# A change to a kernel

A Trainium2 kernel in raw Bass. Each change is traced through the code before it is run; then its result is given, and at the end why.

## The inputs

From the reference program:

~~~python
D_MODEL = 1024
BATCH = 1
SEQ = 2048
DEPTH = 2
MIX_WIDTH = D_MODEL
POOL_WINDOWS = (2, 4, 8, 16)
POOL_WIDTH = MIX_WIDTH // 2
POOL_GROUP = POOL_WIDTH // len(POOL_WINDOWS)
HGRN_WIDTH = MIX_WIDTH - POOL_WIDTH
HGRN_EXPAND = 128
HGRN_HEADS = HGRN_WIDTH // HGRN_EXPAND
HGRN_HEAD_I = HGRN_WIDTH // HGRN_HEADS
HGRN_FDIM = HGRN_HEADS * HGRN_EXPAND
HGRN_CHUNK = 64
EVEN_IN = POOL_WIDTH + 2 * HGRN_FDIM + HGRN_WIDTH + MIX_WIDTH
RWKV_HEAD = 64
RWKV_HEADS = MIX_WIDTH // RWKV_HEAD
DECAY_LORA = 64
ICL_LORA = 64
VALUE_LORA = 32
N_EVEN = (DEPTH + 1) // 2
N_ODD = DEPTH // 2
NORM_EPS = 1e-6
LNX_EPS = 64e-5
F32 = jnp.float32
kernel_name = "hybrid_pool_hgrn2_rwkv7_adaln"
_drawn_inputs = setup_inputs
def setup_inputs(seed: int = 0) -> dict:
    key = jax.random.key(seed)
    ks = iter(jax.random.split(key, 32))
    def nrm(shape, scale):
        return scale * jax.random.normal(next(ks), shape, F32)
    D, W = D_MODEL, MIX_WIDTH
    return {
        "x": nrm((BATCH, SEQ, D), 1.0),
        "c": nrm((BATCH, D), 1.0),
        "ada_w": nrm((DEPTH, D, 3 * D), D ** -0.5),
        "ada_b": nrm((DEPTH, 3 * D), 0.01),
        "pre_g": 1.0 + nrm((DEPTH, D), 0.05),
        "post_g": 1.0 + nrm((DEPTH, D), 0.05),
        "ev_w_in": nrm((N_EVEN, D, EVEN_IN), D ** -0.5),
        "ev_w_out": nrm((N_EVEN, W, D), W ** -0.5),
        "pool_w": nrm((N_EVEN, len(POOL_WINDOWS), POOL_GROUP, POOL_GROUP), POOL_GROUP ** -0.5),
        "pool_scale": 1.0 + nrm((N_EVEN, POOL_WIDTH), 0.1),
        "hgrn_lb_logits": nrm((N_EVEN, HGRN_FDIM), 0.5),
        "hgrn_onorm_g": 1.0 + nrm((N_EVEN, HGRN_WIDTH), 0.05),
        "rw_mu": jax.random.uniform(next(ks), (N_ODD, 6, D), F32),
        "rw_w_rkvz": nrm((N_ODD, 4, D, W), D ** -0.5),
        "rw_w0": jax.random.uniform(next(ks), (N_ODD, W), F32, -5.0, 0.0),
        "rw_w1": nrm((N_ODD, D, DECAY_LORA), D ** -0.5),
        "rw_w2": nrm((N_ODD, DECAY_LORA, W), 0.1 * DECAY_LORA ** -0.5),
        "rw_a0": nrm((N_ODD, W), 0.1),
        "rw_a1": nrm((N_ODD, D, ICL_LORA), D ** -0.5),
        "rw_a2": nrm((N_ODD, ICL_LORA, W), 0.1 * ICL_LORA ** -0.5),
        "rw_k_k": 0.85 + nrm((N_ODD, W), 0.05),
        "rw_k_a": 1.0 + nrm((N_ODD, W), 0.05),
        "rw_r_k": nrm((N_ODD, RWKV_HEADS, RWKV_HEAD), 0.1),
        "rw_lnx_g": 1.0 + nrm((N_ODD, W), 0.05),
        "rw_lnx_b": nrm((N_ODD, W), 0.01),
        "rw_w_out": nrm((N_ODD, W, D), W ** -0.5),
        "rw_v0": nrm((N_ODD - 1, W), 0.1),
        "rw_v1": nrm((N_ODD - 1, D, VALUE_LORA), D ** -0.5),
        "rw_v2": nrm((N_ODD - 1, VALUE_LORA, W), 0.1 * VALUE_LORA ** -0.5),
    }
def setup_inputs(seed=0):
    import zlib
    import numpy as np
    out = dict(_drawn_inputs(seed))
    spreads = {}
    factors = {'ada_b': 2.941,
     'rw_w1': 7.691,
     'rw_w2': 8.0,
     'rw_a0': 2.972,
     'rw_lnx_g': 3.032,
     'rw_lnx_b': 8.0}
    for name, (base, spread) in spreads.items():
        noise = np.random.default_rng([zlib.crc32(name.encode()), seed]).standard_normal(out[name].shape)
        drawn = base * np.exp(spread * noise) if base else spread * noise
        out[name] = jnp.asarray(drawn.astype(out[name].dtype))
    for name, factor in factors.items():
        out[name] = (out[name] * factor).astype(out[name].dtype)
    return out
~~~

## The kernel

This version passes the check below. Parts that the changes do not touch are left out, as marked.

~~~python
from contextlib import ExitStack
import concourse.bass as bass
import concourse.mybir as mybir
from concourse.alu_op_type import AluOpType as ALU
ACT = mybir.ActivationFunctionType
F32 = mybir.dt.float32
I32 = mybir.dt.int32
U8 = mybir.dt.uint8
ds = bass.ds
P = 128
D = 1024
KC = D // P
SEQ = 2048
TB = 512
JT = TB // P
HG = 4
RP = 8
NP = 6
# ... lines 19 to 25 left out
GROUPS = [(0, 1), (2,), (3,)]
# ... lines 27 to 42 left out
SLOTS = 8
# ... lines 44 to 49 left out
ROWS_A = {"ada_b": 0, "pre_g": 48, "c": 64, "pool_scale": 72, "onorm": 76, "lb": 80}
N_A = 84
# ... lines 52 to 86 left out
class Own:
    def __init__(self, eng, sem):
        self.eng, self.sem, self.n = eng, sem, 0
# ... lines 90 to 93 left out
    def wait(self, n=None):
        self.eng.wait_ge(self.sem, self.n if n is None else n)
    def restart(self):
        if self.n:
            self.wait()
            self.eng.sem_clear(self.sem)
            self.n = 0
def build(nc, io, n_blocks=SEQ // TB):
    ctx = ExitStack()
    with ctx:
        def sb(name, shape, dt=F32):
            return ctx.enter_context(nc.sbuf_tensor(name, shape, dt))
        bank = [ctx.enter_context(nc.psum_tensor(f"bank{i}", [P, 512], F32)) for i in range(8)]
        MS, XB, UZ, YB = bank[4], bank[5], bank[6], bank[7]
        OB = bank[5]
        LV = [bank[6], bank[7]]
# ... lines 110 to 112 left out
        xres = arena[:, 0:4096].rearrange("p (j d) -> p j d", j=JT)
        hT = arena[:, 4096:8200].rearrange("p (k t) -> p k t", k=KC)
        xm = sb("xm", [P, 4 * KC * TB])
        yT = sb("yT", [P, KC * TB])
        yTv = yT[:, :].rearrange("p (k t) -> p k t", k=KC)
        wring_h = sb("wring", [P, SLOTS * 1024 + 8])
        wring = wring_h[:, 0:SLOTS * 1024].rearrange("p (s n) -> p s n", s=SLOTS)
        h_in = wring_h[:, 4096:4096 + KC * (TB + 1)].rearrange("p (k t) -> p k t", k=KC)
        gpost1 = sb("gpost1", [P, D])
# ... lines 122 to 131 left out
        g1 = sb("g1", [P, 2, KC])
        shift = sb("shift", [P, 2, KC])
# ... lines 134 to 140 left out
        stat = sb("stat", [P, 3, 12])
# ... lines 142 to 159 left out
        reset128, poolw, Scur, ones = aview(TB), aview(128), aview(128), aview(128)
# ... lines 161 to 164 left out
        gpost = [aview(D), gpost1[:, :]]
        h1T = aview(KC * (TB + 1)).rearrange("p (k t) -> p k t", k=KC)
        PA, cond, invwin, hlast = aview(N_A), aview(KC), aview(HG), aview(KC)
# ... lines 168 to 172 left out
        XS = 8192
# ... lines 174 to 192 left out
        r_kn = r_k
        r_ec = [rview(NCH) for _ in range(2)]
        r_x1, r_t = rview(D), rview(TB)
        assert rpos[0] <= ARENA, rpos[0]
# ... lines 197 to 213 stand in the diff
        mx_a mx lo_in lo_r b0_ready b0_free b1_ready b1_free ms_ready ms_free w2_free
        r_ksq r_tbm r_rs r_scan r_dec k_used r_rk r_arbk v_tr v_tok bk_tr bkt sc_ready sc_free
        h_rst x_set q_set y0 iq_ready iq ixy_ready ixy ch_x ch_xs ch_yv ch_u ch_us ch_z ch_m ch_pm y_ready y_sb r_sig r_var r_done""".split()
        S = {n: ctx.enter_context(nc.semaphore(n)) for n in names}
        su_ada = [ctx.enter_context(nc.semaphore(f"su_ada{i}")) for i in range(4)]
        x_in = [ctx.enter_context(nc.semaphore(f"x_in{j}")) for j in range(JT)]
        x_pre = [ctx.enter_context(nc.semaphore(f"x_pre{j}")) for j in range(JT)]
        x_out = [ctx.enter_context(nc.semaphore(f"x_out{j}")) for j in range(JT)]
        r_save = [ctx.enter_context(nc.semaphore(f"r_save{j}")) for j in range(JT)]
        w_in = [ctx.enter_context(nc.semaphore(f"w_in{s}")) for s in range(SLOTS)]
        w_used = [ctx.enter_context(nc.semaphore(f"w_used{s}")) for s in range(SLOTS)]
        block = ctx.enter_context(nc.Block())
        x_v = io["x"].rearrange("o (n j p) d -> (o n) p j d", j=JT, p=P)
        out_v = io["out"].rearrange("o (n j p) d -> (o n) p j d", j=JT, p=P)
        w_in_v = io["ev_w_in"][0].rearrange("(k p) (s g e) -> s g p k e", p=P, s=NP, g=HG)
        w_out_v = [io["ev_w_out"][0].rearrange("(k p) n -> k p n", p=P),
                   io["rw_w_out"][0].rearrange("(k p) n -> k p n", p=P)]
        rkvz_v = io["rw_w_rkvz"][0].rearrange("m (k p) (g e) -> m g p k e", p=P, g=RP)
# ... lines 232 to 235 left out
        MIX_TO = [2, 3, 2, 3, 0, 1]
# ... lines 237 to 253 left out
        def _(sp):
            n_rows = 0
            for src, at, dst in (
                    [(io["ada_b"].rearrange("l (r c) -> (l r) c", c=P), ROWS_A["ada_b"], rowsA),
                     (io["pre_g"].rearrange("l (r c) -> (l r) c", c=P), ROWS_A["pre_g"], rowsA),
                     (io["c"].rearrange("l (r c) -> (l r) c", c=P), ROWS_A["c"], rowsA),
                     (io["pool_scale"].rearrange("l (r c) -> (l r) c", c=P), ROWS_A["pool_scale"], rowsA),
                     (io["hgrn_onorm_g"].rearrange("l (r c) -> (l r) c", c=P), ROWS_A["onorm"], rowsA),
                     (io["hgrn_lb_logits"].rearrange("l (r c) -> (l r) c", c=P), ROWS_A["lb"], rowsA)]
                    + [(io[n].rearrange("l (r c) -> (l r) c", c=P), ROWS_B[m], rowsB) for n, m in
                       [("rw_w0", "w0"), ("rw_a0", "a0"), ("rw_k_k", "k_k"), ("rw_k_a", "k_a"),
                        ("rw_lnx_g", "lnx_g"), ("rw_lnx_b", "lnx_b")]]
                    + [(io["rw_r_k"].rearrange("l (r x) c -> (l r) (x c)", x=2), ROWS_B["r_k"], rowsB),
                       (io["rw_mu"].rearrange("l m (r c) -> (l m r) c", c=P), ROWS_B["mu"], rowsB)]):
# ... lines 268 to 283 stand in the diff
            def slot_k(slot):
# ... lines 285 to 290 stand in the diff
            def save_input(b):
                sp.wait_ge(S["n_ev_act"], (norm_at(b, 1) + 1) * 4)
                sp.wait_ge(S["h1"], b + 1)
                sp.dma_start(h1_mem[b:b + 1][0], h1T.rearrange("p k t -> p (k t)")).then_inc(S["h1_save"], 16)
# ... lines 295 to 297 left out
            def gates(v):
                if v < NU:
                    sp.wait_ge(S["w2_free"], 1 + v)
                    for i, n in enumerate(("rw_w2", "rw_a2")):
                        sp.dma_start(w2a2[64 * i:64 * i + 64, v % 2, :], io[n][0, :, ds(v % RP * P, P)]).then_inc(S["w2_in"], 16)
            def small_weights(B):
                sp.wait_ge(w_used[LORA_SLOT], 1 + use(LORA_SLOT, "lo", B))
                for i, n in enumerate(("rw_w1", "rw_a1")):
                    sp.dma_start(slot_k(LORA_SLOT)[:, :, 64 * i:64 * i + 64],
                                 io[n][0].rearrange("(k p) e -> p k e", p=P)).then_inc(w_in[LORA_SLOT] if i else S["lo_in"], 16)
            def layer_input(B):
                for s in range(4, 8):
                    sp.wait_ge(w_used[s], 1 + use(s, "h", B))
                sp.wait_ge(S["h1_save"], 16 * (B + 1))
                for i in range(4):
# ... lines 313 to 321 stand in the diff
                for j in range(JT):
                    sp.dma_start(xres[:, j, :], x_v[b:b + 1][0][:, j, :]).then_inc(x_in[j], 16)
                group_weights(b, 2)
                group_weights(b, 3)
# ... lines 326 to 329 left out
                for j in range(JT):
# ... lines 331 to 336 left out
                    sp.wait_ge(S["ob"], b * 8 + 2 * (j + 1))
                    sp.dma_start(resid[b:b + 1][0][:, j * D:(j + 1) * D], xres[:, j, :]).then_inc(r_save[j], 16)
# ... lines 339 to 341 left out
            def old_rows(b, j):
                sp.wait_ge(x_out[j - 1] if j else x_out[JT - 1], 16 * (b + 1 if j else b) + 16)
                sp.wait_ge(r_save[j], 16 * (b + 1))
                sp.dma_start(r_x1, resid[b:b + 1][0][:, j * D:(j + 1) * D]).then_inc(S["r_load"], 16)
            def new_rows(b, j):
                sp.wait_ge(S["ob"], 8 * n_blocks + 8 * b + 2 * (j + 1))
                sp.dma_start(out_v[b:b + 1][0][:, j, :], r_x1).then_inc(x_out[j], 16)
# ... lines 349 to 389 left out
            for j in range(JT):
                sp.wait_ge(x_out[j], (n_blocks + 1) * 16)
        @block.tensor
        def _(pe):
            pe.wait_ge(S["su_iota"], 6)
            pe.wait_ge(S["su_rows"], 14 * 16)
# ... lines 396 to 421 stand in the diff
                U, q = b * HG + g, g % 2
                for n in range(n0, n1):
                    i, k = n // KC, n % KC
                    pj = bank[(NP * q + i) % 4]
                    if k == 0:
                        pe.wait_ge(w_in[i], (use(i, "hg", b, g) + 1) * 16)
                        pe.wait_ge(S["hp_ev"], 1 + U * NP + (i - 3 if i >= 4 else 0))
                    w = wring[:, i, :].rearrange("p (k e) -> p k e", k=KC)
# ... lines 430 to 438 left out
            def hgrn_mix(b, g):
# ... lines 440 to 444 left out
                        hgrn_proj(b, g + 1, done, n)
                    else:
                        out_begun(b, early_at(done) if done else 0, early_at(n))
                    done = n
# ... lines 449 to 454 stand in the diff
                    if n >= 2:
                        pe.wait_ge(S["h_lvc"], U * (LEVELS + 1) + n - 1)
                    for c in range(JT):
                        cc = slice(c * HC, (c + 1) * HC)
                        lhs, rhs = (h_k, h_sq) if n == 0 else (h_Z[n % 2], h_Z[n % 2])
                        mm = pe.matmul(LV[n % 2][:, cc], lhs[:, cc], rhs[:, cc], start=True, stop=True)
                    mm.then_inc(S["h_lv"], 1)
                ahead(HP_AT_POOL)
                pe.wait_ge(S["h_y"], 1 + U)
                pe.wait_ge(S["pw_in"], (U + 1) * 16)
                pe.wait_ge(S["h_pp"], U + 1)
                pe.matmul(MS[:, :], poolw[:, :], h_pp, start=True, stop=True).then_inc(S["h_po"], 1)
                ahead(HP_AT_KEYS)
                pe.wait_ge(S["h_kd"], U + 1)
                pe.wait_ge(S["h_pooled"], 1 + U + 1)
                for c in range(JT):
                    cc = slice(c * HC, (c + 1) * HC)
                    mm = pe.transpose(MS[:, cc], h_kd[:, cc], ident[:, :])
                mm.then_inc(S["h_kt"], 1)
# ... lines 474 to 479 stand in the diff
                    if c:
                        ahead(HP_AT_CHAIN + c)
                    pe.wait_ge(S["h_s"], U * (JT + 1) + c + 1)
                    pe.matmul(OB[:, cc], Scur[:, :], h_en[:, cc], start=True, stop=False)
# ... lines 484 to 486 left out
                    pe.matmul(MS[:, 0:HC], h_kdT[:, cc], h_vT[q][:, cc], start=True, stop=True).then_inc(S["h_sz"], 1)
# ... lines 488 to 490 left out
                pe.matmul(MS[:, :], ones[:, :], h_sqo, start=True, stop=True).then_inc(S["h_ss"], 1)
                ahead(NP * KC)
            def out_begun(b, e0, e1):
                for e in range(e0, e1):
                    k, n = OUT0_EARLY[e]
                    if e == 0:
                        pe.wait_ge(S["h_y"], 1 + b * HG + 2)
                        pe.wait_ge(S["hp_ev"], 1 + (b + 1) * HG * NP - 1)
                    if k == 0 and n == 3:
                        pe.wait_ge(S["hp_ev"], 1 + (b + 1) * HG * NP)
                    if (k, n) == (2, 0):
                        pe.wait_ge(S["h_y"], 1 + b * HG + 3)
# ... lines 503 to 513 left out
            def out_proj(b, l, early=True):
                if l == 0:
                    pe.wait_ge(S["h_y"], 1 + (b + 1) * HG)
                else:
                    pe.wait_ge(S["r_done"], 1 + (b + 1) * RP)
                for gi, tiles in enumerate(GROUPS):
# ... lines 520 to 528 left out
                    for k in order:
# ... lines 530 to 537 left out
                        if gi == len(GROUPS) - 1 and k != order[-1]:
                            mm.then_inc(w_used[k], 1)
# ... lines 540 to 564 left out
            def lora_up(v, i):
# ... lines 566 to 570 left out
                pe.matmul(bank[1][:, :], w2a2[r, v % 2, :], lora[r, :], start=True, stop=True).then_inc(S["b1_ready"], 1)
            def key_sum(v):
                pe.wait_ge(S["r_ksq"], v + 1)
                pe.wait_ge(S["b1_free"], turn(BANK1, "ks", v))
                pe.matmul(bank[1][:, :], blk[:, :], r_ta, start=True, stop=True).then_inc(S["b1_ready"], 1)
# ... lines 576 to 708 left out
            def period(v):
# ... lines 710 to 751 left out
                if inv:
                    project(v + 1, PROJ_Z, 0, KC)
                else:
                    pe.wait_ge(S["r_done"], 1 + v)
# ... lines 756 to 762 stand in the diff
                    pe.wait_ge(S["hp_ev"], 1 + (b * HG + 1) * NP)
                    norm_transposes(b - 1, 1)
                for g in range(HG):
                    hgrn_mix(b, g)
                out_proj(b, 0)
                if b + 1 < n_blocks:
                    hgrn_proj(b + 1, 0, 0, NP * KC)
            norm_transposes(n_blocks - 1, 1)
# ... lines 771 to 781 left out
        def _(act):
            own = Own(act, S["own_act"])
            act.wait_ge(S["su_tr"], 2)
            act.copy(PA[:, :], MS[:, 0:N_A]).then_inc(S["su_param"], 1)
            act.copy(PB[:, :], XB[:, 0:N_B]).then_inc(S["su_param"], 1)
            act.wait_ge(S["su_param"], 2)
# ... lines 788 to 794 stand in the diff
                act.activation(out, out, ACT.Exp, scale=-0.5).then_inc(ready, 1)
            def norm_squares(b, l, gi):
                for j in GROUPS[gi]:
                    if l == 0:
                        act.wait_ge(x_pre[j], (b + 1) * 16)
# ... lines 800 to 806 stand in the diff
                    .then_inc(S["n_std"], 1)
            def norm_evac(b, l):
                n = norm_at(b, l)
                if l and b:
                    act.wait_ge(S["h1_save"], b * 16)
                for k in range(0, KC, 2):
                    act.wait_ge(S["n_tr"], n * KC + k + 1)
                    act.activation((h1T if l else hT)[:, k, 1:1 + TB], bank[k % 4][:, :], ACT.Identity, bias=shift[:, l, k:k + 1],
                                   scale=g1[:, l, k:k + 1]).then_inc(S["n_ev_act"], 1)
            def hgrn_evac(b, g, i):
# ... lines 817 to 820 left out
                act.wait_ge(S["hp_ready"], U * NP + i + 1)
                act.nop().then_inc(w_used[i], 1)
                act.copy(dst, bank[(NP * q + i) % 4][:, :]).then_inc(S["hp_ev"], 1)
            def hgrn_exps(b, g):
                U, q = b * HG + g, g % 2
                act.wait_ge(S["hp_ev"], 1 + U * NP + PROJ_F + 1)
# ... lines 827 to 832 left out
            def hgrn_gates(b, g):
# ... lines 834 to 838 left out
                act.activation(h_e1, h_e1, ACT.Ln, bias=c_one).then_inc(S["h_sp"], 1)
                act.wait_ge(S["h_enc"], U + 1)
                act.activation(h_l2, h_l2, ACT.Ln, bias=c_one, scale=lb[:, g:g + 1]).then_inc(S["h_l2"], 1)
                if g:
                    hgrn_evac(b, g, PROJ_GH)
                    act.wait_ge(S["h_s"], U * (JT + 1))
                    act.wait_ge(S["h_pooled"], 1 + U)
                act.wait_ge(S["hp_ev"], 1 + (U + 1) * NP)
# ... lines 847 to 854 left out
            def hgrn_act(b, g):
# ... lines 856 to 859 left out
                act.wait_ge(S["h_y"], 1 + U)
# ... lines 861 to 876 left out
                act.copy(h_kdT, MS[:, :]).then_inc(S["h_kdT"], 1)
                ahead(4)
                act.wait_ge(S["h_o"], U + 1)
                act.activation(h_sqo, OB[:, :], ACT.Square).then_inc(S["h_osq"], 1)
# ... lines 881 to 886 left out
            def out_squares(b, l, gi):
                n0 = (l * n_blocks + b) * 8
                for j in GROUPS[gi]:
                    for n in (2 * j, 2 * j + 1):
                        act.wait_ge(S["op_ready"], n0 + n + 1)
                        if n == 7:
                            act.nop().then_inc(w_used[3 if l == 0 and b == n_blocks - 1 else 7], 1)
                        if l:
                            own.wait()
                        own(act.activation(r_t if l else xm[:, n * 512:(n + 1) * 512], bank[n][:, :], ACT.Square,
                                           accum_out=stat[:, 2, n:n + 1]))
# ... lines 898 to 902 left out
                for j in GROUPS[gi]:
                    ins = act.activation(stat[:, 1, 8 + j:9 + j], stat[:, 2, 2 * j:2 * j + 1], ACT.Sqrt,
                                         bias=stat[:, 0, 8 + j:9 + j], scale=1.0 / D)
# ... lines 906 to 998 left out
            def period_act(v):
# ... lines 1000 to 1014 left out
                if v >= 1:
                    act.wait_ge(S["b1_ready"], turn(BANK1, "var", v - 1) + 1)
                    act.copy(r_yd, bank[1][:, :]).then_inc(S["b1_free"], 1)
# ... lines 1018 to 1040 left out
                if pre:
                    act.activation(r_tb, r_tb, ACT.Exp, scale=-0.5, bias=c_ss).then_inc(S["r_rs"], 1)
# ... lines 1043 to 1062 left out
                own.restart()
            def decays(v):
                act.wait_ge(S["r_scan"], v + 1)
                act.wait_ge(S["k_used"], v + 1)
                own(act.activation(r_pv, r_cs, ACT.Exp, scale=DECAY))
                own(act.activation(r_sw, r_sw, ACT.Exp, scale=-DECAY))
                own.wait()
# ... lines 1070 to 1075 stand in the diff
                for i in range(NP):
                    hgrn_evac(b, 0, i)
                hgrn_exps(b, 0)
                if b:
                    norm_evac(b - 1, 1)
# ... lines 1081 to 1083 left out
                if b + 1 < n_blocks:
                    for gi in range(len(GROUPS)):
# ... lines 1086 to 1112 left out
            act.activation(r_tb, r_tb, ACT.Exp, scale=-0.5, bias=c_ss).then_inc(S["r_rs"], 1)
# ... lines 1114 to 1121 left out
            act.nop().then_inc(S["ms_free"], 1)
# ... lines 1123 to 1128 left out
        def _(dve):
            own = Own(dve, S["own_dve"])
            V = dve
            def step(ins):
                own(ins)
                own.wait()
            V.wait_ge(S["su_iota"], 3)
# ... lines 1136 to 1146 left out
            V.tensor_scalar(ident[:, :], m_x, 0.0, None, ALU.is_equal).then_inc(S["su_iota"], 3)
# ... lines 1148 to 1187 left out
            V.wait_ge(S["su_csig"], 1)
            step(V.tensor_tensor(cond[:, :], cond[:, :], PA[:, ROWS_A["c"]:ROWS_A["c"] + KC], ALU.mult))
            own(V.tensor_scalar(omu[:, :], PB[:, ROWS_B["mu"]:ROWS_B["mu"] + 6 * KC], -1.0, 1.0, ALU.mult, ALU.add))
            own(V.tensor_scalar(omka[:, :], PB[:, ROWS_B["k_a"]:ROWS_B["k_a"] + RP], -1.0, 1.0, ALU.mult, ALU.add))
            lg = PA[:, ROWS_A["lb"]:ROWS_A["lb"] + HG]
            V.tensor_tensor(lbv[:, 0, :], lg, lg, ALU.subtract).then_inc(S["su_lbe"], 1)
            V.wait_ge(S["su_csig"], 2)
            step(V.reciprocal(lbv[:, 2, :], lbv[:, 1, :]))
# ... lines 1196 to 1229 stand in the diff
                step(V.reciprocal(stat[:, 1, j0:j1], stat[:, 1, j0:j1]))
                for j in GROUPS[gi]:
                    if l:
# ... lines 1233 to 1238 stand in the diff
                    V.wait_ge(S["h1_save"], b * 16)
                for k in range(1, KC, 2):
                    V.wait_ge(S["n_tr"], n * KC + k + 1)
                    V.tensor_scalar((h1T if l else hT)[:, k, 1:1 + TB], bank[k % 4][:, :], g1[:, l, k:k + 1], shift[:, l, k:k + 1],
                                    ALU.mult, ALU.add).then_inc(S["n_ev_dve"], 1)
# ... lines 1244 to 1253 left out
            def hgrn_decays(b, g):
# ... lines 1255 to 1261 left out
                V.tensor_tensor_scan(h_cum, reset128[:, :], h_e1, 0.0, ALU.mult, ALU.add).then_inc(S["h_cum"], 1)
            def hgrn_output(b, g):
# ... lines 1264 to 1267 left out
                V.tensor_tensor(yTv[:, g + HG, :], h_sqo, h_sgh[q], ALU.mult).then_inc(S["h_y"], 1)
            def hgrn(b, g):
# ... lines 1270 to 1277 left out
                def scores(n):
# ... lines 1279 to 1281 left out
                    if n == 0:
                        V.tensor_tensor(sc, lv, ident[:, None, :].to_broadcast([P, JT, HC]), ALU.mult).then_inc(S["h_lvc"], 1)
# ... lines 1284 to 1311 left out
                V.tensor_tensor(dv, cv, cv[:, :, HC - 1:HC].to_broadcast([P, JT, HC]), ALU.subtract).then_inc(S["h_dk"], 1)
# ... lines 1313 to 1325 left out
                V.nop().then_inc(S["pw_free"], 1)
                V.scalar_tensor_tensor(out=yTv[:, g, :], in0=MS[:, :], scalar=PA[:, ROWS_A["pool_scale"] + g:ROWS_A["pool_scale"] + g + 1],
                                       in1=h_sgp, op0=ALU.mult, op1=ALU.mult).then_inc(S["h_pooled"], 1)
                if g + 1 < HG:
                    hgrn_clamp(b, g + 1)
                for c in range(JT):
                    V.wait_ge(S["h_sz"], U * JT + c + 1)
                    V.wait_ge(S["h_s"], U * (JT + 1) + c + 1)
                    V.scalar_tensor_tensor(out=Scur[:, :], in0=Scur[:, :], scalar=h_ec[:, c * HC + HC - 1:c * HC + HC],
                                           in1=MS[:, 0:HC], op0=ALU.mult, op1=ALU.add).then_inc(S["h_s"], 1)
# ... lines 1336 to 1358 left out
            def mix(B, kind, k0=0, k1=KC):
                for k in range(k0, k1):
                    c = ROWS_B["mu"] + MIX_MU[kind] * KC + k
                    to = xmv[MIX_TO[kind]][:, k, :]
# ... lines 1363 to 1411 left out
            def rwkv_masks(v):
# ... lines 1413 to 1429 left out
                V.nop().then_inc(S["y0"], 1)
# ... lines 1431 to 1443 left out
            def rwkv_quarter(v, x):
# ... lines 1445 to 1451 left out
                for c in range(2 * x, 2 * x + 2):
# ... lines 1453 to 1460 left out
                    V.scalar_tensor_tensor(out=M, in0=UZ[:, 0:64], scalar=r_ec[v % 2][:, c:c + 1],
                                           in1=r_pm, op0=ALU.mult, op1=ALU.add).then_inc(S["ch_m"], 1)
# ... lines 1463 to 1466 left out
            def rwkv_finish(v):
# ... lines 1468 to 1470 left out
                V.tensor_tensor(yTv[:, v % RP, :], r_y, r_z[v % 2], ALU.mult).then_inc(S["r_done"], 1)
            def rwkv_bonus(v):
                V.wait_ge(S["ms_ready"], turn(BANKM, "rk", v) + 1)
                V.wait_ge(S["b0_free"], turn(BANK0, "v", v) + 1)
                V.tensor_tensor(r_bv[v % 2], MS[:, :], r_v, ALU.mult).then_inc(S["ms_free"], 1)
            def rwkv_period(v):
# ... lines 1477 to 1514 left out
                if first:
                    mix(B, MIX_W, 5, KC)
                    mix(B, MIX_A)
                if second_:
# ... lines 1519 to 1536 stand in the diff
                    for gi in range(len(GROUPS)):
                        norm_scale(b + 1, 0, gi)
                residual(b, 0, 0)
                if b + 1 < n_blocks:
                    norm_evac(b + 1, 0)
                for gi in range(1, len(GROUPS)):
# ... lines 1543 to 1545 left out
                for gi in range(len(GROUPS)):
# ... lines 1547 to 1568 left out
        def _(gp):
            own = Own(gp, S["own_pool"])
            gp.iota(i_s, [[0, 128]], base=0, channel_multiplier=1).then_inc(S["su_iota"], 1)
            gp.iota(i_t, [[1, 128]], base=0, channel_multiplier=0).then_inc(S["su_iota"], 1)
            gp.iota(i_r, [[1, TB]], base=0, channel_multiplier=0).then_inc(S["su_iota"], 1)
            def windows(b, gg, q):
# ... lines 1575 to 1577 left out
                gp.wait_ge(S["h_pooled"], 1 + U)
                gp.wait_ge(S["hp_ev"], 1 + U * NP + PROJ_U + 1)
# ... lines 1580 to 1583 left out
                for w in range(HG):
                    o = 1 << w
                    lo = 2 * o - 1
                    ins = gp.tensor_tensor(ws[:, w, lo:528], src[:, lo:528], src[:, lo - o:528 - o], ALU.add)
# ... lines 1588 to 1590 left out
                gp.nop().then_inc(S["h_win"], 1)
# ... lines 1592 to 1595 left out
            for b in range(n_blocks):
                if b:
                    gp.wait_ge(S["h_y"], 1 + b * HG)
                for j in range(JT):
                    gp.dma_start(xm[:, XP + j * D:XP + (j + 1) * D], x_v[b:b + 1][0][:, j, :]).then_inc(x_pre[j], 16)
# ... lines 1601 to 1606 left out
            for v in range(NU):
# ... lines 1608 to 1614 left out
                gp.nop().then_inc(S["x_set"], 1)
                for k in range(1, LV_INV + 1):
                    gp.wait_ge(S["ixy_ready"], v * 2 * LV_INV + 2 * k)
                    gp.tensor_copy(r_Q[:, k % 2, :].rearrange("p (c e) -> p c e", e=64),
                                   ident64[:, None, :].to_broadcast([P, NCH, 64])).then_inc(S["q_set"], 1)
# ... lines 1620 to 1623 left out
def kernel(**inputs):
# ... lines 1625 to 1629 left out
    arrays, io = {}, {}
    for name in _INS:
        a = _np.ascontiguousarray(inputs[name])
        arrays[f"in_{name}"] = a
        io[name] = nc.dram_tensor(f"in_{name}", a.shape, _mybir.dt.from_np(a.dtype), kind="ExternalInput").ap()
    io["out"] = nc.dram_tensor("out_0", (1, SEQ, D), F32, kind="ExternalOutput").ap()
# ... lines 1636 to 1638 left out
~~~

## The check

Each version is built for the chip and then run in the instruction-level simulator with its race detector on. The run must end, and the outputs must be finite and agree with the reference within bounds. A version can fail by a data race, a semaphore race, a deadlock, NaN or inf, wrong values, a read of memory that it has not written, or a refusal by the build. The simulator fills memory that was never written with NaN and refuses most reads of bytes that still belong to an earlier tile. The race detector takes semaphore waits and drains, with what follows from them, as order. Queue order serves between TensorE's matmuls and transposes, except in the row-tile case below; on another engine it does not order a compute instruction's write after an earlier compute instruction's read, whatever the distance. It also counts as data races, when nothing orders them, two engines on one PSUM bank and 32-partition quadrant, reads included; two matmuls from different row tiles of one tiling mode into one bank and quadrant; and two Pool instructions in which different Q7 cores both read or both write the same 16 partitions, the cores being counted from each operand's start partition. A wait on an engine's compute instruction covers its earlier compute instructions. Most reads of SBUF or PSUM bytes last written under another tensor's name are refused, padding included.

## Change 1, to the kernel above

~~~diff
--- before.py
+++ after.py
@@ -197,17 +197,20 @@
         h1_mem = nc.dram_tensor("layer_input", [n_blocks, P, KC * (TB + 1)], F32, kind="Internal").ap()
         resid = nc.dram_tensor("residual_scratch", [n_blocks, P, JT * D], F32, kind="Internal").ap()
         ada_w = [xm[:, i * 3072:(i + 1) * 3072] for i in range(4)]
-        ada_acc = [wring[:, 3 * i:3 * i + 3, :].rearrange("p s n -> p (s n)") for i in range(2)]
+        ada_acc0 = yT[:, 0:3 * D]
+        ada_acc1 = [wring[:, 6, :], wring[:, 7, :], gpost1[:, :]]
+        ADA1 = [(t, k) for t in (2, 0, 1) for k in range(KC)]
         rowsA = wring[:, 3, 0:128]
         rowsB = wring[:, 3, 128:256]
         m_s, m_t, m_x, m_y = (wring[:, 4, i * 128:(i + 1) * 128] for i in range(4))
         i_s, i_t, i_x, i_y = (wring[:, 5, i * 128:(i + 1) * 128].bitcast(I32) for i in range(4))
         i_r = wring[:, 6, 0:TB].bitcast(I32)
         i_r2 = wring[:, 6, 512:1024].bitcast(I32)
-        postb = [wring[:, 7 - i, :] for i in range(2)]
+        postb0 = wring[:, 7, :]
+        adab1, postb1 = xres[:, 0, :], xres[:, 1, :]
         m_ge = wring[:, 4, 512:640]
         m_le = wring[:, 4, 640:768]
-        names = """su_rows su_post su_iota su_tr su_param su_csig su_cond su_lbe su_acc su_accd su_mm
+        names = """su_rows su_post su_iota su_tr su_param su_csig su_cond su_lbe su_accd su_mm su_fin
         su_done passed own_dve own_act own_pool r_load h1 h1_save n_std n_xn n_tr n_ev_act n_ev_dve w2_in pw_in
         pw_free hp_ready hp_ev h_sig h_gate h_sp h_en h_enc h_l2 h_lsu h_k h_cum h_ec h_dif h_e h_z h_lv h_lvc h_dk h_ek
         h_kd h_kt h_kdT h_qd h_win h_pp h_po h_pooled h_s h_sz h_o h_osq h_ss h_rn h_y op_ready op_std ob
@@ -268,16 +271,19 @@
                 sp.dma_start(dst[at:at + src.shape[0], :], src).then_inc(S["su_rows"], 16)
                 n_rows += 1
             assert n_rows == 14
-            for i in range(2 * KC):
-                if i >= 4:
-                    sp.wait_ge(S["su_accd"], i - 3)
-                sp.dma_start(ada_w[i % 4], io["ada_w"][i // KC, (i % KC) * P:(i % KC + 1) * P, :]).then_inc(su_ada[i % 4], 16)
-                if i % KC == 0:
-                    if i:
-                        sp.wait_ge(S["su_accd"], 1)
-                    sp.dma_start(postb[i // KC], io["post_g"][i // KC:i // KC + 1, :].to_broadcast([P, D])).then_inc(S["su_post"], 16)
-                    sp.dma_start(gpost[i // KC], io["ada_b"][i // KC:i // KC + 1, 2 * D:3 * D].to_broadcast([P, D])).then_inc(S["su_post"], 16)
-            sp.wait_ge(S["su_done"], 1)
+            for k in range(KC):
+                if k >= 4:
+                    sp.wait_ge(S["su_accd"], k - 3)
+                sp.dma_start(ada_w[k % 4], io["ada_w"][0, k * P:(k + 1) * P, :]).then_inc(su_ada[k % 4], 16)
+                if k == 0:
+                    sp.dma_start(postb0, io["post_g"][0:1, :].to_broadcast([P, D])).then_inc(S["su_post"], 16)
+                    sp.dma_start(gpost[0], io["ada_b"][0:1, 2 * D:3 * D].to_broadcast([P, D])).then_inc(S["su_post"], 16)
+            def ada_rows(n0, n1):
+                for n in range(n0, n1):
+                    t, k = ADA1[n]
+                    if n >= 4:
+                        sp.wait_ge(S["su_accd"], KC + n - 3)
+                    sp.dma_start(xres[:, n % 4, :], io["ada_w"][1, k * P:(k + 1) * P, t * D:(t + 1) * D]).then_inc(su_ada[n % 4], 16)
             def load(slot, what, src, dst=None):
                 sp.wait_ge(w_used[slot], 1 + use(slot, *what))
                 sp.dma_start(wring[:, slot, :] if dst is None else dst, src).then_inc(w_in[slot], 16)
@@ -285,6 +291,8 @@
                 return wring[:, slot, :].rearrange("p (k e) -> p k e", k=KC)
             def group_weights(b, g):
                 for s in range(NP):
+                    if b == 0 and g == 1:
+                        ada_rows(ADA_CUT[s], ADA_CUT[s + 1])
                     load(s, ("hg", b, g), w_in_v[PROJ_GROUP[s], g:g + 1][0], slot_k(s))
                 sp.wait_ge(S["pw_free"], 1 + b * HG + g)
                 sp.dma_start(poolw, io["pool_w"][0, g:g + 1][0]).then_inc(S["pw_in"], 16)
@@ -313,9 +321,17 @@
                     n = 2 * (TB + 1)
                     sp.dma_start(wring_h[:, 4096 + i * n:4096 + (i + 1) * n], h1_mem[B:B + 1][0][:, i * n:(i + 1) * n])\
                         .then_inc(w_in[4 + i], 16)
+            ADA_CUT = [9, 12, 15, 18, 21, 23, 24]
             group_weights(0, 0)
+            sp.wait_ge(S["n_std"], len(GROUPS))
+            ada_rows(0, ADA_CUT[0])
             for b in range(n_blocks):
                 group_weights(b, 1)
+                if b == 0:
+                    sp.wait_ge(S["su_accd"], KC + len(ADA1))
+                    sp.dma_start(postb1, io["post_g"][1:2, :].to_broadcast([P, D])).then_inc(S["su_post"], 16)
+                    sp.dma_start(adab1, io["ada_b"][1:2, 2 * D:3 * D].to_broadcast([P, D])).then_inc(S["su_post"], 16)
+                    sp.wait_ge(S["su_fin"], 2)
                 if b:
                     save_input(b - 1)
                     sp.wait_ge(S["n_tr"], (norm_at(b - 1, 1) + 1) * KC)
@@ -396,26 +412,26 @@
             pe.transpose(MS[:, 0:N_A], rowsA[0:N_A, :], ident[0:N_A, 0:N_A]).then_inc(S["su_tr"], 1)
             pe.transpose(XB[:, 0:N_B], rowsB[0:N_B, :], ident[0:N_B, 0:N_B]).then_inc(S["su_tr"], 1)
             pe.wait_ge(S["su_param"], 2)
-            for l in range(2):
-                pe.wait_ge(S["su_accd"], KC * (l + 1))
+            def ada_columns(to, acc):
                 for e in range(2 * KC):
-                    mm = pe.matmul(bank[4 + l][:, e:e + 1], ada_acc[l][:, e * P:(e + 1) * P], ones[:, 0:1], start=True, stop=True)
+                    mm = pe.matmul(to[:, e:e + 1], acc[e // KC][:, e % KC * P:(e % KC + 1) * P], ones[:, 0:1], start=True, stop=True)
                 mm.then_inc(S["su_mm"], 1)
+            def ada_gate(to, acc):
                 for e in range(2):
-                    mm = pe.matmul(bank[2 * l + e][:, :], ones[:, :], ada_acc[l][:, 2 * D + e * 512:2 * D + (e + 1) * 512],
-                                   start=True, stop=True)
+                    mm = pe.matmul(to[e][:, :], ones[:, :], acc[:, e * 512:(e + 1) * 512], start=True, stop=True)
                 mm.then_inc(S["su_mm"], 1)
-            pe.wait_ge(S["su_done"], 1)
-            def norm_transposes(b, l):
+            def norm_transposes(b, l, k0=0, k1=KC):
                 n = norm_at(b, l)
                 pe.wait_ge(S["n_xn"], n * 4 + 4)
-                for k in range(KC):
+                for k in range(k0, k1):
                     if k >= 4:
                         pe.wait_ge(S["n_ev_dve"] if k % 2 else S["n_ev_act"], n * 4 + (k - 4) // 2 + 1)
                     for j in range(JT):
                         rows = xres[:, j, :] if l else xm[:, XP + j * D:XP + (j + 1) * D]
                         mm = pe.transpose(bank[k % 4][:, j * P:(j + 1) * P], rows[:, k * P:(k + 1) * P], ident[:, :])
                     mm.then_inc(S["n_tr"], 1)
+                if k1 < KC:
+                    return
                 pe.wait_ge(S["n_ev_act"], n * 4 + 4)
                 pe.wait_ge(S["n_ev_dve"], n * 4 + 4)
             def hgrn_proj(b, g, n0, n1):
@@ -449,6 +465,8 @@
                 if g:
                     ahead(HP_AT_LEVEL[0])
                     pe.wait_ge(S["h_lvc"], U * (LEVELS + 1))
+                if b == 0:
+                    pe.wait_ge(S["su_fin"], min(g, 2) + 1)
                 for n in range(LEVELS + 1):
                     ahead(HP_AT_LEVEL[n])
                     pe.wait_ge(S["h_z"], U * (LEVELS + 1) + n + 1)
@@ -474,6 +492,11 @@
                 ahead(HP_AT_CHAIN)
                 pe.wait_ge(S["h_qd"], U + 1)
                 pe.wait_ge(S["h_lvc"], (U + 1) * (LEVELS + 1))
+                if b == 0 and g == 0:
+                    pe.wait_ge(S["su_accd"], KC + len(ADA1))
+                    ada_gate(LV, ada_acc1[2])
+                if b == 0 and g == 1:
+                    ada_columns(LV[0], ada_acc1)
                 pe.wait_ge(S["h_kdT"], U + 1)
                 for c in range(JT):
                     cc = slice(c * HC, (c + 1) * HC)
@@ -756,7 +779,11 @@
                 quarter(v, 3)
                 if (v + 3) % RP == 0 and v + 3 < NU:
                     lora_down((v + 3) // RP)
-            norm_transposes(0, 0)
+            norm_transposes(0, 0, 0, 4)
+            pe.wait_ge(S["su_accd"], KC)
+            ada_columns(MS, [ada_acc0[:, 0:D], ada_acc0[:, D:2 * D]])
+            norm_transposes(0, 0, 4, KC)
+            ada_gate(LV, ada_acc0[:, 2 * D:3 * D])
             hgrn_proj(0, 0, 0, NP * KC)
             for b in range(n_blocks):
                 if b:
@@ -788,7 +815,7 @@
             act.activation(cond[:, :], PA[:, ROWS_A["c"]:ROWS_A["c"] + KC], ACT.Sigmoid).then_inc(S["su_csig"], 1)
             act.wait_ge(S["su_lbe"], 1)
             act.activation(lbv[:, 1, :], lbv[:, 0, :], ACT.Exp).then_inc(S["su_csig"], 1)
-            act.wait_ge(S["su_done"], 1)
+            act.wait_ge(S["su_iota"], 6)
             def rstd(out, in_, n, bias, ready):
                 own(act.activation(out, in_, ACT.Ln, bias=bias, scale=1.0 / n))
                 own.wait()
@@ -800,7 +827,8 @@
                     else:
                         act.wait_ge(S["ob"], b * 8 + 2 * (j + 1))
                     x_at = xres[:, j, :] if l else xm[:, XP + j * D:XP + (j + 1) * D]
-                    own(act.activation(xm[:, XS + j * D:XS + (j + 1) * D], x_at, ACT.Square, accum_out=stat[:, 0, 4 * l + j:4 * l + j + 1]))
+                    to = xres[:, j, :] if b == 0 and l == 0 else xm[:, XS + j * D:XS + (j + 1) * D]
+                    own(act.activation(to, x_at, ACT.Square, accum_out=stat[:, 0, 4 * l + j:4 * l + j + 1]))
                 own.wait()
                 j0, j1 = 4 * l + GROUPS[gi][0], 4 * l + GROUPS[gi][-1] + 1
                 act.activation(stat[:, 1, j0:j1], stat[:, 0, j0:j1], ACT.Sqrt, bias=eps_norm, scale=1.0 / D)\
@@ -1070,6 +1098,7 @@
                 act.activation(r_cs, r_cs, ACT.Exp, scale=-DECAY).then_inc(S["r_dec"], 1)
             for gi in range(len(GROUPS)):
                 norm_squares(0, 0, gi)
+            act.wait_ge(S["su_done"], 1)
             norm_evac(0, 0)
             own.restart()
             for b in range(n_blocks):
@@ -1196,34 +1225,11 @@
             step(V.tensor_tensor(lbv[:, 2, :], lbv[:, 2, :], lbv[:, 1, :], ALU.mult))
             step(V.tensor_tensor(lbv[:, 0, :], lbv[:, 2, :], lbv[:, 2, :], ALU.subtract))
             step(V.tensor_scalar(lbv[:, 1, :], lbv[:, 0, :], -1.0, 1.0, ALU.mult, ALU.add))
-            for l in range(2):
-                for k in range(KC):
-                    V.wait_ge(su_ada[k % 4], ((l * KC + k) // 4 + 1) * 16)
-                    if k == 0:
-                        V.tensor_scalar(ada_acc[l], ada_w[k % 4], cond[:, k:k + 1], None, ALU.mult).then_inc(S["su_accd"], 1)
-                    else:
-                        V.wait_ge(S["su_accd"], l * KC + k)
-                        V.scalar_tensor_tensor(out=ada_acc[l], in0=ada_w[k % 4], scalar=cond[:, k:k + 1], in1=ada_acc[l],
-                                               op0=ALU.mult, op1=ALU.add).then_inc(S["su_accd"], 1)
-            for l in range(2):
-                V.wait_ge(S["su_mm"], 2 * l + 2)
-                V.wait_ge(S["su_post"], 32 * (l + 1))
-                bias = PA[:, ROWS_A["ada_b"] + 24 * l:ROWS_A["ada_b"] + 24 * l + 24]
-                own(V.tensor_tensor(shift[:, l, :], bank[4 + l][:, 0:KC], bias[:, 0:KC], ALU.add))
-                step(V.tensor_tensor(g1[:, l, :], bank[4 + l][:, KC:2 * KC], bias[:, KC:2 * KC], ALU.add))
-                pg = PA[:, ROWS_A["pre_g"] + KC * l:ROWS_A["pre_g"] + KC * l + KC]
-                own(V.scalar_tensor_tensor(out=g1[:, l, :], in0=g1[:, l, :], scalar=1.0, in1=pg, op0=ALU.add, op1=ALU.mult))
-                for e in range(2):
-                    ee = slice(e * 512, (e + 1) * 512)
-                    step(V.tensor_tensor(gpost[l][:, ee], gpost[l][:, ee], bank[2 * l + e][:, :], ALU.add))
-                step(V.tensor_tensor(gpost[l], gpost[l], postb[l], ALU.mult))
             own.wait()
-            for sem in [S["hp_ev"], S["h_y"], S["h_pooled"], S["pw_free"], S["r_done"], S["w2_free"]] + w_used:
+            for sem in [S["hp_ev"], S["h_y"], S["h_pooled"], S["pw_free"], S["r_done"], S["w2_free"]] + w_used[0:NP]:
                 V.sem_inc(sem, 1)
             for sem in x_out:
                 V.sem_inc(sem, 16)
-            V.nop().then_inc(S["su_done"], 1)
-            own.restart()
             def norm_scale(b, l, gi):
                 j0, j1 = 4 * l + GROUPS[gi][0], 4 * l + GROUPS[gi][-1] + 1
                 V.wait_ge(S["n_std"], norm_at(b, l) * len(GROUPS) + gi + 1)
@@ -1233,6 +1239,42 @@
                         V.wait_ge(r_save[j], (b + 1) * 16)
                     rows = xres[:, j, :] if l else xm[:, XP + j * D:XP + (j + 1) * D]
                     V.tensor_scalar(rows, rows, stat[:, 1, 4 * l + j:4 * l + j + 1], None, ALU.mult).then_inc(S["n_xn"], 1)
+            for k in range(KC):
+                V.wait_ge(su_ada[k % 4], (k // 4 + 1) * 16)
+                if k == 0:
+                    V.tensor_scalar(ada_acc0, ada_w[k % 4], cond[:, k:k + 1], None, ALU.mult).then_inc(S["su_accd"], 1)
+                else:
+                    V.wait_ge(S["su_accd"], k)
+                    V.scalar_tensor_tensor(out=ada_acc0, in0=ada_w[k % 4], scalar=cond[:, k:k + 1], in1=ada_acc0,
+                                           op0=ALU.mult, op1=ALU.add).then_inc(S["su_accd"], 1)
+                if k == 5:
+                    for gi in range(len(GROUPS)):
+                        norm_scale(0, 0, gi)
+            def ada_rows(n0, n1):
+                for n in range(n0, n1):
+                    t, k = ADA1[n]
+                    V.wait_ge(su_ada[n % 4], ((KC + n) // 4 + 1) * 16)
+                    if k == 0:
+                        V.tensor_scalar(ada_acc1[t], xres[:, n % 4, :], cond[:, k:k + 1], None, ALU.mult).then_inc(S["su_accd"], 1)
+                    else:
+                        V.wait_ge(S["su_accd"], KC + n)
+                        V.scalar_tensor_tensor(out=ada_acc1[t], in0=xres[:, n % 4, :], scalar=cond[:, k:k + 1], in1=ada_acc1[t],
+                                               op0=ALU.mult, op1=ALU.add).then_inc(S["su_accd"], 1)
+            def ada_finish_columns(l, sums):
+                bias = PA[:, ROWS_A["ada_b"] + 24 * l:ROWS_A["ada_b"] + 24 * l + 24]
+                own(V.tensor_tensor(shift[:, l, :], sums[:, 0:KC], bias[:, 0:KC], ALU.add))
+                step(V.tensor_tensor(g1[:, l, :], sums[:, KC:2 * KC], bias[:, KC:2 * KC], ALU.add))
+                pg = PA[:, ROWS_A["pre_g"] + KC * l:ROWS_A["pre_g"] + KC * l + KC]
+                step(V.scalar_tensor_tensor(out=g1[:, l, :], in0=g1[:, l, :], scalar=1.0, in1=pg, op0=ALU.add, op1=ALU.mult))
+            def ada_finish_gate(l, sums, row, post):
+                V.wait_ge(S["su_post"], 32 * (l + 1))
+                for e in range(2):
+                    ee = slice(e * 512, (e + 1) * 512)
+                    step(V.tensor_tensor(gpost[l][:, ee], row[:, ee], sums[e][:, :], ALU.add))
+                step(V.tensor_tensor(gpost[l], gpost[l], post, ALU.mult))
+            V.wait_ge(S["su_mm"], 1)
+            ada_finish_columns(0, MS)
+            V.nop().then_inc(S["su_done"], 1)
             def norm_evac(b, l):
                 n = norm_at(b, l)
                 if l and b:
@@ -1519,18 +1561,34 @@
                     mix(B, MIX_V, 5, KC)
                 rwkv_quarter(v, 3)
                 own.restart()
-            for gi in range(len(GROUPS)):
-                norm_scale(0, 0, gi)
             norm_evac(0, 0)
+            V.wait_ge(S["su_mm"], 2)
+            ada_finish_gate(0, LV, gpost[0], postb0)
+            V.nop().then_inc(S["su_fin"], 1)
             own.restart()
+            ada_rows(0, 12)
             for b in range(n_blocks):
                 hgrn_clamp(b, 0)
+                if b == 0:
+                    ada_rows(12, 20)
                 if b:
                     norm_evac(b - 1, 1)
                     norm_edges(b - 1)
                 hgrn_decays(b, 0)
+                if b == 0:
+                    ada_rows(20, len(ADA1))
                 for g in range(HG):
                     hgrn(b, g)
+                    if b == 0 and g == 0:
+                        V.wait_ge(S["su_mm"], 3)
+                        ada_finish_gate(1, LV, adab1, postb1)
+                        V.nop().then_inc(S["su_fin"], 1)
+                    if b == 0 and g == 1:
+                        V.wait_ge(S["su_mm"], 4)
+                        ada_finish_columns(1, LV[0])
+                        for sem in w_used[NP:]:
+                            V.sem_inc(sem, 1)
+                        V.nop().then_inc(S["su_fin"], 1)
                 if b == 0:
                     own(V.tensor_copy(corr[:, 0, :, :], corr[:, 1, :, :]))
                 if b + 1 < n_blocks:
~~~

### Trace

1. Hunks in order.
- H1: `ada_acc0` moves to `yT[:, 0:3072]`. `ada_acc1` is wring slot 6, slot 7 and `gpost1`. `ADA1` has 24 entries, with t = 2, 0, 1. `postb0` is slot 7. `adab1` and `postb1` are xres rows 0 and 1. `su_fin` is added.
- H2: SP loads layer 0 only. The wait on `su_done` goes. The new `ada_rows` loads into `xres[:, n % 4, :]`.
- H3, H4: `ada_rows` 0..8 follow `group_weights(0, 0)` and `n_std >= 3`. Rows 9..23 go inside `group_weights(0, 1)`. Then come `postb1`, `adab1` and `su_fin >= 2`.
- H5: PE helpers `ada_columns` and `ada_gate`, a split `norm_transposes`, and the `su_done` wait goes.
- H6, H7: PE waits on `su_fin`. The layer 1 gate goes into LV at g = 0 and the columns into LV[0] at g = 1.
- H8: new PE start order.
- H9 to H11: ACT waits `su_iota >= 6`, writes the first squares into xres, and waits `su_done` before `norm_evac(0, 0)`.
- H12 to H14: DVE releases `w_used[0:6]` early and `w_used[6:]` late. Accumulation and finishing are split.

2. Counts.
- `su_accd` reaches 8 after layer 0, and row n raises it to 9 + n, ending at 32.
- SP row n = 4 waits `su_accd >= 9`, so row 0 has been read before xres row 0 is refilled. Row 23 waits 28, which is row 19, the same slot 3.
- `su_ada`: layer 0 leaves 32 on each semaphore. Row 0 waits (8 // 4 + 1)·16 = 48, and row 23 waits (31 // 4 + 1)·16 = 128, which is 2 + 6 loads. One load is in flight per semaphore.
- `su_mm` counts 1 for columns 0, 2 for gate 0, 3 for gate 1 and 4 for columns 1. The DVE waits match.

3. Does the start deadlock? PE transposes k = 0..3 need `n_xn >= 4`. DVE gives it at k == 5 after `n_std`, which ACT raises after `x_pre`. None of these depends on PE. PE then waits `su_accd >= 8` and writes MS, DVE finishes and raises `su_done`, both engines evacuate, and transposes 4..7 proceed. There is no cycle.

4. Do the ada rows deadlock?
- SP rows 4..8 need DVE rows 0..4. DVE reaches `ada_rows(0, 12)` after `su_mm >= 2`, which does not need SP.
- Rows 9..11 come before `load(0, ("hg", 0, 1))`, so DVE finishes rows 0..11.
- That load waits for ACT's `hgrn_evac(0, 0, 0)`, which follows the group 0 projection and needs only weights already issued.
- Rows 12..14 need `su_accd >= 17..19` (rows 8..10). Row 15 needs 20 (row 11). Rows 16..19 need DVE rows 12..15, after `hgrn_clamp(0, 0)`. Row 20 needs row 16, and rows 21..23 need 17..19.
- The loads between them wait only for group 0 evacuations.
- The waits of `hgrn_clamp` are left out. Nothing printed makes it depend on group 1 weights.
- SP's `su_fin >= 2` needs `hgrn(0, 0)`, which uses group 1 weights at most, and these are issued earlier.
- Slots 6 and 7 are released after `hgrn(0, 1)`. Group weights use slots 0..5 only, so no printed wait forms a cycle.

5. The early release of `w_used[0:6]`. `group_weights(0, 0)` overwrites slots 3, 4 and 5 (`rowsA`, `rowsB`, the masks, the iotas). The chain for slot 3 is PE transposes → `su_tr` → ACT copies → `su_param` → sigmoid → `su_csig`, and DVE waits on `su_csig` before the `sem_inc`. DVE's own mask reads are covered by `own.wait()` on a later instruction. The old accumulators no longer sit in slots 0..5, so this release is ordered.

6. Early `x_pre` against `ada_w`. The Pool loop has `if b:` before its wait, so b = 0 prefetches at once into `xm[:, XP + j*D ...]`. `ada_w` spans xm 0..12287 of 16384. XS = 8192 collides with it, which explains the redirect of the squares to xres. XP is left out. Four rows of 1024 fit exactly at 12288..16383, but the printed lines do not show that value.

7. The removed `act.wait_ge(su_done)`. ACT's Sqrt reads `eps_norm`, and now only `su_iota >= 6` comes before it: three Pool iotas plus DVE's `ident` increment of 3. That covers DVE writes up to the `ident` line. ACT also waits `su_lbe >= 1`, which is raised by a DVE instruction printed after the left-out set-up block 1148 to 1187. A wait on an engine's compute instruction covers its earlier compute instructions, so constants written there are ordered before the Sqrt.

8. xres.
- ACT's squares are followed by `own.wait()` and then the Sqrt, which raises `n_std`. SP waits `n_std >= 3` before row 0.
- `postb1` and `adab1` wait `su_accd >= 32`. They are read after `su_post >= 64`.
- The x loads come after `su_fin >= 2`.
- That increment sits on a `V.nop()`. The Trainium skill, "PSUM — Partial Sum Buffer", warns that a trailing nop is not a completion signal. Here each finish ends in `step(...)`, whose `own.wait()` completes before the nop, and that closes the gap.

9. `su_post`. Two DMAs are in flight and the wait is for 32. The next pair is issued after `su_accd >= 32`, which comes after DVE's wait for 32 in DVE order. The waits cannot be met by the wrong pair.

10. `ada_acc1`.
- Slot 7 holds `postb0` until `ada_finish_gate(0)` completes through `step`. The first write, at row 16, comes later.
- Slot 6 iotas were read before `own.wait()`.
- The k == 0 rows have no `su_accd` wait, but each writes a fresh buffer.
- `gpost1` is the accumulator. PE reads it after `su_accd >= 32`, and DVE overwrites it after `su_mm >= 3`.
- Columns 1 reads slots 6 and 7 after that same earlier wait, and the slots are released after `su_mm >= 4`.

11. PSUM, first part.
- Columns 0 into MS: ACT's copy of MS is covered by `su_param >= 2`.
- DVE's MS reads complete before `su_done` and its evacuations, which PE waits on at the end of `norm_transposes`.
- Gate 0 writes banks 6 and 7. PE waits `su_fin >= 1` before level 0 at g = 0.

12. PSUM, layer 1.
- Gate 1 follows `h_lvc >= (U+1)(LEVELS+1)`, so the scores' reads of LV are done.
- DVE reads LV after `hgrn(0, 0)`, and PE's g = 1 levels wait `su_fin >= 2`. At g = 2 they wait for 3, after `ada_finish_columns(1)`, and g = 3 also waits for 3.
- Could `out_begun` write banks 6 and 7? It runs only for the last group, after `su_fin >= 3`.
- All matmuls use `start=True` and single groups. The operands are SBUF and the outputs are at most 512 columns.
- Each DVE finish operation has at most one PSUM input.

13. yT as `ada_acc0`. PE reads it last in gate 0, which raises `su_mm` to 2. DVE waits for that before any `yTv` write in `hgrn`. `g1[:, 1]`, `shift[:, 1]` and `gpost[1]` are first used after block 0. The value layout is t = 0 shift, 1 scale, 2 gate, and `acc[e // KC]` matches the old column ranges.

14. Same-engine neighbours. The removed `own.restart()` only leaves the count running until the later restart. `norm_scale`'s reciprocal is stepped. `n_xn` and `n_std` counts are unchanged.

15. Weighing. No printed line gives a race, a cycle or a wrong count. The riskiest new accesses are the LV writes of gate 1 and columns 1, closed by `pe.wait_ge(S["su_fin"], min(g, 2) + 1)` and the `h_lvc` wait, and the reuse of xres, closed by `n_std` and `su_fin >= 2`. The remaining doubt lies in left-out lines (XP, the waits of `hgrn_clamp`). A pass is forecast.

Verdict before the run: it passes the check (chance of passing: 66 in 100).

### Result

The version failed with a semaphore race.

~~~text
SemaphoreRace: SP (I-95) increments semaphore 210:su_ada0 from 32 to 48 and is not ordered after DVE (I-28379)'s wait for it >= 32, which can be met by SP (I-73) (incremented it to 32) and also by this update: on hardware the wait may pass after either.
~~~

## Trying a fix

SP raises `su_ada0` from 32 to 48 while nothing orders that after DVE's wait for at least 32. The 48 belongs to layer 1 row n = 0, loaded into `xres[:, 0, :]`. The 32 is layer 0's second load on that semaphore, awaited by DVE at k = 4. Row 0 follows only `n_std >= 3`, which ACT raises from `x_pre` and its squares without regard to that wait, because `if n >= 4:` exempts rows 0..3. Neither DMA is ordered after the other either. Rows 1..3 have the same gap against DVE's waits at k = 5..7. A repair must order each load after DVE's previous wait on its semaphore. `su_accd >= KC + n - 3` gives 5..8 for rows 0..3, exactly DVE's steps k = 4..7, so the existing wait only has to lose its guard. The old loop had this order throughout, since its guard exempted only the very first four loads.

~~~diff
--- before.py
+++ after.py
@@ -282,6 +282,5 @@
                 for n in range(n0, n1):
                     t, k = ADA1[n]
-                    if n >= 4:
-                        sp.wait_ge(S["su_accd"], KC + n - 3)
+                    sp.wait_ge(S["su_accd"], KC + n - 3)
                     sp.dma_start(xres[:, n % 4, :], io["ada_w"][1, k * P:(k + 1) * P, t * D:(t + 1) * D]).then_inc(su_ada[n % 4], 16)
             def load(slot, what, src, dst=None):
~~~

Rows 0..3 now wait for counts 5..8, each raised by a DVE instruction behind its wait for 32 on the same `su_ada` semaphore; later rows keep their order. No cycle arises: those DVE steps need layer 0 loads already issued, and the scaling after k = 5 needs ACT, the Pool prefetch and the earlier set-up, none of which waits for rows 0 to 3. `n_std` still guards the squares in xres. The remaining risk is a second fault behind this one, most likely in a buffer whose left-out alias lost the old `su_done` order. Chance of passing: 77 in 100.

The patched version passed the check.

The run confirms that ordering rows 0 to 3 after DVE's steps k = 4 to 7 removes the semaphore race, and no further fault showed. It does not show that rows 1 to 3 raced on their own, and the patched version was not run on a chip. The patch cures the fault. Each of these four loads is now issued only after the DVE step that waited for 32 on its semaphore. Two sentences of the text before the run are too strong. Row 0 did not follow "only" `n_std >= 3`: SP had also waited for `su_accd >= 4` at k = 7 and for the slots of group 0, but none of these covers DVE's wait at k = 4. The order chosen is also not the only one that "a repair must" give: order after the increments that DVE's wait counted, or separate semaphores for layer 1, would serve too. No other printed line needs mending.

## Why change 1 failed

An increment that a wait did not count is safe when it is ordered after that wait, or after the increments that the wait counted. Before the change, `sp.wait_ge(S["su_accd"], i - 3)` gave load 8 that order.

A chip is exposed too, if the k = 4 load is late. The Trainium skill, "DMA: Bandwidth & Descriptors", reports that a later DMA's early completions can fill a shared count, so DVE could read a partly landed `ada_w[0]`.

The trace in hindsight. Step 2 went wrong: "One load is in flight per semaphore." Its totals of 48 and 128 are correct. It tested the gating only for rows 4 and 23 and assumed the same for rows 0 to 3.

Their destination, xres, is a different buffer from `ada_w`, so the buffer needed no `su_accd` wait, but the shared semaphore did. Step 8 checked row 0 only against ACT's squares through `n_std >= 3`, which says nothing about DVE's wait at k = 4.

No step listed the wait lost when the loop of 16 loads was split, the `i - 3` wait for i = 8 to 11. Step 15, "No printed line gives a race", is false as a result. Two smaller sentences are too wide, though no cycle follows from them. Step 3 says "None of these depends on PE", but ACT reaches its squares only after `act.wait_ge(S["su_tr"], 2)`, which PE's earlier set-up transposes raise. Step 4 says that `su_mm >= 2` "does not need SP", but PE's gate 0 needs `su_accd >= 8` and so SP's layer 0 loads, which are issued earlier. The patched version puts that wait back for rows 0 to 3.

To carry over. When a DMA ring is split or moved to new buffers but keeps its semaphores, check the first loads of the second part. Each that the consumer's last wait on that semaphore from the first part does not count must be ordered after that wait, or after the increments which that wait counted; otherwise it needs a semaphore of its own.
